# A change to a kernel

A Trainium2 kernel in raw Bass. Each change is traced through the code before it is run; then its result is given, and at the end why.

## The inputs

From the reference program:

~~~python
D_MODEL = 1024
BATCH = 1
SEQ = 256
DEPTH = 1
HEAD_DIM = 64
MIX_WIDTH = D_MODEL
FOX_WIDTH = MIX_WIDTH // 2
SB_WIDTH = MIX_WIDTH - FOX_WIDTH
N_FOX_HEADS = FOX_WIDTH // HEAD_DIM
N_SB_HEADS = SB_WIDTH // HEAD_DIM
IN_PROJ_WIDTH = 3 * FOX_WIDTH + 3 * SB_WIDTH + N_FOX_HEADS
Q_BLOCK = 128
N_MEM = 256
N_XATTN_HEADS = 4
XATTN_HEAD_DIM = D_MODEL // N_XATTN_HEADS
N_GROUPS = 4
EXPERTS_PER_GROUP = 4
N_EXPERTS = N_GROUPS * EXPERTS_PER_GROUP
TOP_K_IN_GROUP = 2
D_FF_EXPERT = D_MODEL // 4
EPS = 1e-6
DEPTH_2 = 2
GRID_W = 64
CTX_LEN = 256
GROUP_W = D_MODEL // N_GROUPS
A_HEADS = GROUP_W // HEAD_DIM
A_KV_HEADS = A_HEADS // 2
A_WINDOW = 128
BLK = 128
CONV_CH = GROUP_W
CONV_K = 31
C_HEADS = GROUP_W // HEAD_DIM
C_QK_DIM = HEAD_DIM // 2
C_V_DIM = HEAD_DIM
D_HEADS = GROUP_W // HEAD_DIM
NA_KH = 8
NA_KW = 16
FFN_HIDDEN = -(-8 * D_MODEL // (3 * 256)) * 256
IN_WIDTH = sum(PROJ_SIZES)
SPLIT_IDX = tuple(int(v) for v in np.cumsum(PROJ_SIZES)[:-1])
def setup_inputs(seed=0):
    out = dict(first_inputs(seed))
    for name, value in second_inputs(seed + 1).items():
        if name != "x":
            out[name + "_2"] = value
    return out
def setup_inputs(seed=0):
    import zlib
    import numpy as np
    out = dict(_drawn_inputs(seed))
    spreads = {}
    factors = {'norm_fox_out': 2.826,
     'norm_sb_out': 2.811,
     'norm_xattn': 8.0,
     'norm_mem': 8.0,
     'norm_ffn': 3.066,
     'b_router_group': 195.369,
     'b_router_expert': 6.523,
     'attn_sink_2': 34.484,
     'conv_b_2': 8.0,
     'conv_ln_g_2': 10.114,
     'conv_ln_b_2': 50.886,
     'diff_lq1_2': 8.0,
     'diff_lk1_2': 8.0,
     'diff_lq2_2': 7.302,
     'diff_lk2_2': 8.0,
     'diff_subln_g_2': 11.863,
     'na_rpb_2': 44.591,
     'norm_final': 7.928,
     'norm2_g_2': 3.949}
    for name, (base, spread) in spreads.items():
        noise = np.random.default_rng([zlib.crc32(name.encode()), seed]).standard_normal(out[name].shape)
        drawn = base * np.exp(spread * noise) if base else spread * noise
        out[name] = __import__('jax').numpy.asarray(drawn.astype(out[name].dtype))
    for name, factor in factors.items():
        out[name] = (out[name] * factor).astype(out[name].dtype)
    return out
~~~

## The kernel

This version passes the check below. Parts that the changes do not touch are left out, as marked.

~~~python
from contextlib import ExitStack
import numpy as np
import concourse.bass as bass
from concourse import mybir
F32 = mybir.dt.float32
F32R = mybir.dt.float32r
BF16 = mybir.dt.bfloat16
ACT = mybir.ActivationFunctionType
ALU = mybir.AluOpType
AX = mybir.AxisListType
P = 128
D = 1024
KC = D // P
S = 256
ST = S // P
# ... lines 16 to 18 left out
HD = 64
X_HEADS = 4
GROUPS, PER_GROUP = 4, 4
EXPERTS = GROUPS * PER_GROUP
D_EXP = 256
# ... lines 24 to 30 stand in the diff
LAST_PASS = [FIRST_PASS[e] + len(RANK_TILES[rank]) - 1 for e, rank in enumerate(EXPERT_RANKS)]
LAST_OF_TILE = [max(p for p, (_, t) in enumerate(PASSES) if t == tile) for tile in range(SLOT_TILES)]
FIRST_OF_TILE = [min(p for p, (_, t) in enumerate(PASSES) if t == tile) for tile in range(SLOT_TILES)]
LAYERS = 2
GRID_W = 64
# ... lines 36 to 42 left out
W_IN2 = 2560
W2_ORDER = [2, 3, 0, 1, 4, 5, 6, 7, 8, 9]
CONV_FROM = 3
VALUES_AT = 8
NEG = -1e30
# ... lines 48 to 53 stand in the diff
HIGH_SLOTS = 3
ACT_EXP_LN = 6
ACT_SILU = 18
ACT_SIGMOID = 2
VEC_ROWS = [("norm_mix", 8), ("norm_xattn", 8), ("norm_mem", 8), ("norm_ffn", 8), ("norm_final", 8),
# ... lines 59 to 93 left out
        at = np.arange(P) % half
# ... lines 95 to 105 left out
    at, off = {}, 0
    for name, a in parts.items():
        at[name] = (off, a.shape[1])
# ... lines 109 to 118 left out
    def mark(self, key, by=1):
        self.n += by
        self.counts[key] = self.n
        return self.sem, by
    def at(self, key):
        return self.sem, self.counts.get(key, 1)
def weight_tiles(a):
    def cut(w, r0, rows, c0, cols):
        return w[r0:r0 + rows, c0:c0 + cols].rearrange("(k p) c -> p k c", p=P)
    tiles = []
    def add(name, w, r0, rows, c0, cols=TILE_C):
        tiles.append((name, cut(w, r0, rows, c0, cols), rows // P, cols))
    def planned(phase, step=0):
        return ADA_PLAN.get((phase, step), [])
    def ada(items):
# ... lines 134 to 138 left out
        for step in range(11):
# ... lines 140 to 146 left out
    for step in range(11):
# ... lines 148 to 150 left out
    for step in range(8):
# ... lines 152 to 157 left out
            tiles.append((("down", PASSES[p - 1][0]), None, D_EXP // P, D))
# ... lines 159 to 163 left out
        for step in range(60):
# ... lines 165 to 183 left out
ADA_PLAN = {}
# ... lines 185 to 189 left out
        for step in steps:
# ... lines 191 to 196 left out
_plan_ada("gap", 7, range(8))
# ... lines 198 to 205 left out
def mixer_program(nc, a, out, counts):
    tiles = weight_tiles(a)
    tile_at = {t[0]: i for i, t in enumerate(tiles)}
    split_names = [t[0] for t in tiles if t[0][0] != "ada"]
    split_at = {n: i for i, n in enumerate(split_names)}
# ... lines 211 to 217 stand in the diff
        held[slot] = name
    first_expert, last_expert = tile_at["gate", 0], tile_at["down", EXPERTS - 1]
    def leaves(r):
        name = tiles[r][0]
        if name[0] in ("gate", "up"):
# ... lines 223 to 230 stand in the diff
    for r, (name, *_) in enumerate(tiles):
        if r == first_expert:
            free_from.update({RAW_SLOTS + i: -0.5 for i in range(MORE_SLOTS)})
        slot = min((i for i in free_from if i < RAW_SLOTS or name[0] in ("gate", "up")), key=lambda i: (free_from[i], i))
        raw_slot.append(slot)
        raw_before.append(held.get(slot))
        free_from[slot], held[slot] = leaves(r), name
    with ExitStack() as ctx:
# ... lines 239 to 262 left out
        work = sb("work", [P, 4096])
# ... lines 264 to 314 left out
        gates = work[:, G0:G0 + 2 * EXPERTS].rearrange("p (t e) -> p t e", t=ST)
# ... lines 316 to 326 left out
        raw_loaded = [signal(f"raw_loaded{i}") for i in range(RAW_SLOTS + MORE_SLOTS)]
# ... lines 328 to 332 left out
        dve_step = signal("dve_step")
        pool_step = signal("pool_step")
# ... lines 335 to 341 left out
        order_ready = signal("order_ready")
# ... lines 343 to 387 left out
        pool_done = signal("pool_done")
# ... lines 389 to 393 left out
        dve_misc = signal("dve_misc")
# ... lines 395 to 441 left out
        def group(name, banks=1):
# ... lines 443 to 472 left out
        for l in range(LAYERS):
            for stream in MIX_STREAMS[l]:
# ... lines 475 to 479 left out
                for h in range(0, 4, 2):
                    for t in range(ST):
                        waiting = []
                        for x in (h, h + 1):
# ... lines 484 to 489 left out
                            mix_units[l].append(dict(subs=subs, parts=parts, now=waiting if x > h else [],
                                                     group=("C", l, stream), last=x == 3 and t == 1))
# ... lines 492 to 587 left out
        class Step:
            def __init__(self, eng, sig):
                self.eng, self.sig = eng, sig
            def ready(self, ins):
                sem, by = self.sig.mark(self.sig.n + 1)
                ins.then_inc(sem, by)
                self.eng.wait_ge(sem, self.sig.n)
# ... lines 595 to 601 left out
        def more_slot(slot):
            i = slot - RAW_SLOTS
            loads = proj[:, i * KC * 2 * S:(i + 1) * KC * 2 * S].rearrange("p (k c) -> p k c", k=KC)
            return loads[:, :, 0:S], (hid_hi, hid_lo)[i][:, :, 0:S]
        def raw_chunks(r):
            slot = raw_slot[r]
            return raw[:, slot, :].rearrange("p (k c) -> p k c", k=KC) if slot < RAW_SLOTS else more_slot(slot)[0]
        def lo_chunks(r):
            slot = raw_slot[r]
            return w_lo[:, slot, :].rearrange("p (k c) -> p k c", k=KC) if slot < RAW_SLOTS else more_slot(slot)[1]
        def load_first_pair(sp):
            for half in range(2):
                for kind in ("gate", "up"):
                    r = tile_at[kind, 0]
                    ks = slice(half * KC // 2, (half + 1) * KC // 2)
                    sem = raw_loaded[raw_slot[r]].mark((kind, 0), 16) if half else first_loaded.mark(kind, 16)
                    sp.dma_start(raw_chunks(r)[:, ks, :], expert_weights(sp, (kind, 0))[:, ks, :]).then_inc(*sem)
        def load_tiles(sp, first, last):
# ... lines 620 to 625 stand in the diff
                    sp.wait_ge(*gathered.at((KC - 1, 1)))
                if name == ("gate", 0):
                    sp.wait_ge(*tile_used.at(raw_before[tile_at["up", 0]]))
                    sp.wait_ge(*order_ready.at("order"))
                    load_first_pair(sp)
                elif name == ("up", 0):
                    pass
                elif name[0] in ("gate", "up"):
                    sp.dma_start(raw_chunks(r), expert_weights(sp, name)).then_inc(*loaded.mark(name, 16))
                else:
                    dst = raw[:, slot, 0:k * cols].rearrange("p (k c) -> p k c", k=k)
                    if name[0] == "down":
                        sp.dma_start(dst, expert_weights(sp, name)).then_inc(*loaded.mark(name, 16))
                    elif name[0] == "win2" and name[2] == 0:
                        for h in range(4):
                            c0 = (h % 2) * P + (h // 2) * HD
                            sp.dma_start(dst[:, :, c0:c0 + HD], view[:, :, h * HD:(h + 1) * HD])\
                              .then_inc(*loaded.mark(name, 16))
                    else:
                        sp.dma_start(dst, view).then_inc(*loaded.mark(name, 16))
# ... lines 646 to 655 left out
        def act_feed(act, name, ahead=2):
            for i in range(act_fed[0], feed_end(name, ahead)):
# ... lines 658 to 660 left out
                act.wait_ge(*raw_loaded[raw_slot[r]].at(name))
# ... lines 662 to 708 left out
        def pe_mixed(pe, l):
# ... lines 710 to 717 left out
            for m in (1, 0):
                cs = slice(m * P, (m + 1) * P)
                for i, c in enumerate(MIXED_CHUNKS[l]):
                    if m == 1 and c == 6:
                        pe.wait_ge(*dve_out.at(("group", ("D", l, 0))))
# ... lines 723 to 763 left out
        def pe_ada(pe, names, step=0):
            for name in names:
                b = ADA_BATCH[name]
                members = ADA_BATCHES[b]["names"]
                i = members.index(name)
                r = tile_at["ada", *name]
                pe.wait_ge(*raw_loaded[raw_slot[r]].at(("ada", *name)))
                if i == 0 and b > 0:
                    pe.wait_ge(*ada_done.at(b - 1))
                w = raw_chunks(r)
                for c in range(KC):
                    part = c % ADA_PARTS
                    last = pe.matmul(ada_sum(b, slice(part * ADA_ROWS, (part + 1) * ADA_ROWS)),
                                     cond[:, c, C0 - 2 * i:C0 - 2 * i + ADA_ROWS], w[:, c, :],
                                     start=i == 0 and c < ADA_PARTS, stop=ends_batch(name) and c >= KC - ADA_PARTS,
                                     skip_group_check=True)
                last.then_inc(*tile_used.mark(("ada", *name)))
                if ends_batch(name):
                    ada_turn_left.append((b, step))
# ... lines 783 to 790 left out
        def act_ada(act, names):
            for name in names:
                if ends_batch(name):
                    b = ADA_BATCH[name]
                    act.wait_ge(*tile_used.at(("ada", *name)))
                    if b > 0:
                        act.wait_ge(*ada_turned.at(b - 1))
                    act.activation(ada_sums, ada_sum(b), ACT.Copy).then_inc(*ada_copied.mark(b))
        def dve_ada(dve, names):
            for name in names:
                if ends_batch(name):
# ... lines 802 to 806 left out
                    dve.tensor_tensor(mod[:, l, 2 * j:2 * (j + n), :].rearrange("p (i m) s -> p m i s", m=2),
                                      ada_columns(b).rearrange("p m (i s) -> p m i s", s=2),
                                      bias.unsqueeze(3).broadcast_to([P, 2, n, 2]), ALU.add).then_inc(*ada_done.mark(b))
        def ada_planned(phase, step=0):
            return ADA_PLAN.get((phase, step), [])
        def act_norm_squares(act, name, after, parts=(0, 1)):
# ... lines 813 to 926 left out
        def wide(name):
            kind, l = name
            w = S if name in (("n1", 0), ("n2", 1)) else 2 * S
            order = [(0,), (1,)] if name == ("n1", 1) else [(0, 1)] if w > S else [(0,)]
# ... lines 931 to 1076 left out
        def pe_attention(pe, units, fill):
            ring, first = score_ring(units[0]), units[0]["s"][0]
            for i in range(len(units) + 3):
                if i < len(units):
# ... lines 1081 to 1088 left out
                    for n in range(len(unit["subs"][0]["extra"])):
                        for s, sc in zip(unit["s"], unit["subs"]):
                            left, right, c0, width = sc["extra"][n]
# ... lines 1092 to 1106 left out
                if i >= 3 and units[i - 3]["now"]:
# ... lines 1108 to 1110 left out
                    if g["no"] >= g["banks"]:
                        emptied = by_no[g["no"] - g["banks"]]
                        pe.wait_ge(*act_out.at(("group", emptied)))
                        if emptied[0] in ("cross", "A", "D"):
                            pe.wait_ge(*dve_out.at(("group", emptied)))
# ... lines 1116 to 1151 left out
        def dve_attention(dve, units, fill=lambda i: None):
            own = Step(dve, dve_step)
            for i in range(len(units) + 3):
# ... lines 1155 to 1185 left out
                if i >= 3 and units[i - 3]["last"] and units[i - 3]["group"][0] in ("cross", "A", "D"):
                    g = units[i - 3]["group"]
                    dve.wait_ge(*act_out.at(("group", g)))
                    hi, lo, o = group_target(g)
                    dve.tensor_tensor(lo, o, hi.bitcast(F32), ALU.subtract).then_inc(*dve_out.mark(("group", g)))
                fill(i)
        def group_target(g):
            o = bank[groups[g]["bank"]][:, :].rearrange("p (c t) -> p c t", c=2)
            if g[0] == "cross":
                c0, t0 = 2 * g[1], 0
            else:
                c0, t0 = {"A": 0, "D": 6}[g[0]], g[2] * S
            return xn_hi[:, c0:c0 + 2, t0:t0 + S], xn_lo[:, c0:c0 + 2, t0:t0 + S], o
        def act_group_out(act, g):
            if g[0] == "fox":
                act.activation(aux[:, 2 * g[1]:2 * g[1] + 2, :], bank[groups[g]["bank"]][:, :], ACT.Copy)\
                   .then_inc(*act_out.mark(("group", g)))
            elif g[0] == "C":
                act.wait_ge(*xn_ready.at(("subln", 0, 1) if g[1:] == (0, 0) else ("n1", g[1])))
                act.activation(sq[:, 6:8, :], bank[groups[g]["bank"]][:, :], ACT.Copy)\
                   .then_inc(*act_out.mark(("group", g)))
            else:
                hi, _, o = group_target(g)
                act.activation(hi, o, ACT.Copy).then_inc(*act_out.mark(("group", g)))
        PAIRS = FOX_H // 2
        def pe_stick(pe, fill):
            for i in range(PAIRS + 2):
# ... lines 1213 to 1223 left out
                if 1 <= i < PAIRS + 1:
                    for h in (2 * i - 2, 2 * i - 1):
                        z, sp = z_bank(h), sb_sp(h)
# ... lines 1227 to 1348 left out
        def plan_subln(l, step, s, turn):
# ... lines 1350 to 1353 left out
            def squares(act):
                act.wait_ge(*act_out.at(("group", ("C", l, s))))
# ... lines 1356 to 1384 left out
            def low(dve):
                dve.wait_ge(*xhi_ready.at((name, 0)))
                dve.tensor_tensor(lo, y, hi.bitcast(F32), ALU.subtract).then_inc(*xn_ready.mark(name))
# ... lines 1388 to 1395 left out
        def plan_layernorm(l, step):
# ... lines 1397 to 1399 left out
            columns = wide_r[:, 0:blocks], wide_t[:, 0:blocks]
# ... lines 1401 to 1454 left out
            def low(dve):
                dve.wait_ge(*xhi_ready.at(name))
                dve.tensor_tensor(lo, d, hi.bitcast(F32), ALU.subtract).then_inc(*xn_ready.mark(name))
# ... lines 1458 to 1478 left out
        def act_tile(act, name):
# ... lines 1480 to 1482 left out
            one = pair[0][:, :]
# ... lines 1484 to 1551 left out
        def act_silu(act, gate, i, n):
            act.wait_ge(*tile_used.at(gate))
# ... lines 1554 to 1559 left out
            last.then_inc(*act_out.mark(gate))
# ... lines 1561 to 1567 left out
        def act_hidden_high(act, key, i, n, before=None):
# ... lines 1569 to 1579 left out
        def dve_gated(dve, up, key, n):
            dve.wait_ge(*act_out.at((up[0].replace("up", "gate"),) + up[1:]))
            dve.wait_ge(*tile_used.at(up))
            dve.wait_ge(*act_misc.at(("hidden", key - 2) if key >= EXPERTS + 2 else ("expert hidden", key - 2 + len(PASSES) - EXPERTS)))
# ... lines 1584 to 1587 left out
            last.then_inc(*dve_out.mark(up))
        EARLY = 4
# ... lines 1590 to 1593 left out
        HIDDEN_SLOTS = 4
        def hidden_slot(p):
            c0 = 2 * (p % HIDDEN_SLOTS)
# ... lines 1597 to 1615 left out
        def act_pair_high(act, e, half):
            if e == 0 and half == 0:
                act.wait_ge(*first_loaded.at("up"))
                for n in pair_names(0):
                    act.wait_ge(*tile_used.at(high_before[n]))
            else:
                for n in pair_names(e):
                    act.wait_ge(*raw_loaded[raw_slot[tile_at[n]]].at(n))
            if e > 0:
                act.wait_ge(*(tile_used.at(("gate", e - 1)) if half else pair_half_used.at(e - 1)))
# ... lines 1626 to 1633 left out
        def pe_pair(pe, p, chunks):
            e, tile = PASSES[p]
            x_hi, x_lo = slot_rows(tile)
            o = expert_bank(p)[:, :].rearrange("p (m f) -> p m f", m=2)
            for c in chunks:
                if c == 0 and p == 0:
                    pe.wait_ge(*gathered_high.at(KC - 1))
                    pe.wait_ge(*gathered_low.at(KC - 1))
                if c % EARLY == 0 and p == FIRST_PASS[e]:
                    pe.wait_ge(*pair_lo_ready.at((e, c // EARLY)))
                cols = slice(c * TILE_C, (c + 1) * TILE_C)
                hi, lo = w_hi[:, 0:2, cols], side_by_side(w_lo, pair_slots(e), cols)
                pe.matmul(o, x_hi[:, c, :], hi, start=c == 0, stop=False, skip_group_check=True)
                if lo is None:
                    for m, n in enumerate(pair_names(e)):
                        pe.matmul(o[:, m, :], x_hi[:, c, :], lo_chunks(tile_at[n])[:, c, :], start=False, stop=False,
                                  skip_group_check=True)
                else:
                    pe.matmul(o, x_hi[:, c, :], lo, start=False, stop=False, skip_group_check=True)
                last = pe.matmul(o, x_lo[:, c, :], hi, start=False, stop=c == KC - 1, skip_group_check=True)
                if c == EARLY - 1 and p == LAST_PASS[e]:
                    last.then_inc(*pair_half_used.mark(e))
                if c == KC - 1:
                    last.then_inc(*tile_used.mark(("pair", p)))
                    if p == LAST_PASS[e]:
                        tile_used.counts["gate", e] = tile_used.counts["up", e] = tile_used.n
# ... lines 1660 to 1667 left out
        def act_expert_silu(act, p):
            tile = PASSES[p][1]
            act.wait_ge(*tile_used.at(("pair", p)))
            if p == 0:
                act.wait_ge(*slot_gates_ready.at("gates"))
            if p >= 2:
                act.wait_ge(*dve_misc.at(("expert gated", p - 2)))
            act.activation(expert_silu(p), expert_bank(p)[:, 0:TILE_C], ACT.Silu,
                           scale=slot_gates[:, tile, EXPERTS:EXPERTS + 1]).then_inc(*act_out.mark(("gate", p)))
        def dve_expert_gated(dve, p):
            tile, column = PASSES[p][1], gate_column(p)
            dve.wait_ge(*act_out.at(("gate", p)))
# ... lines 1680 to 1682 left out
        def act_expert_hidden(act, p):
            act.wait_ge(*hidden_turned.at(p))
            if p >= HIDDEN_SLOTS:
                act.wait_ge(*tile_used.at(("down pass", p - HIDDEN_SLOTS)))
            act.activation(hidden_slot(p)[0], turned_hidden(p), ACT.Copy).then_inc(*act_misc.mark(("expert hidden", p)))
        def dve_expert_hidden(dve, p):
            dve.wait_ge(*act_misc.at(("expert hidden", p)))
            hi, lo = hidden_slot(p)
            dve.tensor_tensor(lo, turned_hidden(p), hi.bitcast(F32), ALU.subtract).then_inc(*dve_misc.mark(("expert hidden", p)))
        def pe_down(pe, p, between=lambda: None):
# ... lines 1693 to 1713 left out
            last.then_inc(*tile_used.mark(("down pass", p)))
# ... lines 1715 to 1730 left out
        def pe_picks_turned(pe):
            pe.wait_ge(*slot_gates_ready.at("gates"))
# ... lines 1733 to 1748 left out
        def pe_scatter_early(pe):
# ... lines 1750 to 1753 left out
            last.then_inc(*scattered.mark("early"))
# ... lines 1755 to 1783 left out
        def pe_gather(pe):
            pe.wait_ge(*rows_high.at(3))
            pe.wait_ge(*rows_low.at(3))
            pe.wait_ge(*dve_misc.at("pick slots"))
            for c in range(KC):
                for i, v in enumerate((hid_hi, hid_lo)):
                    n = 2 * c + i
                    if c >= 3:
                        pe.wait_ge(*(gathered_low if i else gathered_high).at(c - 3))
                    for t in range(ST):
# ... lines 1794 to 1801 stand in the diff
                act.activation(hid_hi[:, c, S:S + P], src[:, S:SLOTS], ACT.Copy).then_inc(*gathered_high.mark(c))
        def dve_gathered(dve):
            for c in range(KC):
                src = gather_bank(2 * c + 1)
# ... lines 1806 to 1808 left out
        scratch = work[:, 3072:3072 + 400]
        R = lambda a, n, inner: scratch[:, a - 128:a - 128 + n].rearrange("p (t x) -> p t x", t=ST)
        logits = scratch[:, 0:40].rearrange("p (t x) -> p t x", t=ST)
        g_exp, g_max, g_sum = R(170, 8, 1), scratch[:, 40:42], scratch[:, 58:60]
        e_diff, e_exp = scratch[:, 288:290], scratch[:, 290:292]
        token_new = scratch[:, 320:322]
        token_rstd, bias_all = scratch[:, 298:300], scratch[:, 300:320]
        order_scratch = work[:, 1024:2048]
        below, ranks = order_scratch[:, 4:20], order_scratch[:, 20:24]
        in_rank, rank_parts = order_scratch[:, 24:40], order_scratch[:, 40:56]
        rank_group = order_scratch[:, 56:60]
        order = order_scratch[:, 60:64].bitcast(mybir.dt.int32)
        count_keys, count_parts = order_scratch[:, 0:4], order_scratch[:, 64:80]
        rank_counts, rank_base = order_scratch[:, 80:84], order_scratch[:, 84:88]
        base_parts, group_base = order_scratch[:, 88:104], order_scratch[:, 104:108]
        places, token_slot = order_scratch[:, 108:116], order_scratch[:, 116:118]
        rank_terms, token_rank = order_scratch[:, 120:152], order_scratch[:, 152:160]
        own_gates, gate_columns = order_scratch[:, 160:168], order_scratch[:, 168:202]
        slot_gates = order_scratch[:, 208:208 + SLOT_TILES * (EXPERTS + 1)].rearrange("p (i e) -> p i e", i=SLOT_TILES)
        group_ones = R(200, 8, 1)
# ... lines 1829 to 1835 stand in the diff
            act.activation(e_exp, e_diff, ACT.Exp).then_inc(*act_misc.mark("expert exp"))
        def token_wide(v, n):
            return v.unsqueeze(2).broadcast_to([P, ST, n])
        def first_of_max(dve, own, v, top, n, rank, score, best, onehot):
            own.ready(dve.tensor_tensor(score, v, token_wide(top, n), ALU.is_equal))
            own.ready(dve.tensor_tensor(score, score, const(rank).unsqueeze(1).broadcast_to([P, ST, n]), ALU.mult))
            own.ready(dve.tensor_reduce(best, score, AX.X, ALU.max))
            return dve.tensor_tensor(onehot, score, token_wide(best, n), ALU.is_equal)
        def dve_router_groups(dve):
            own = Step(dve, dve_step)
# ... lines 1846 to 1848 left out
            for t in range(ST):
                ins = dve.scalar_tensor_tensor(out=logits[:, t, :], in0=bank[6][:, t * 20:t * 20 + 20],
                                               scalar=token_rstd[:, t:t + 1], in1=bias_all, op0=ALU.mult, op1=ALU.add)
            own.ready(ins)
            lg = logits[:, :, 0:GROUPS]
            own.ready(dve.tensor_reduce(g_max, lg, AX.X, ALU.max))
            first_of_max(dve, own, lg, g_max, GROUPS, "rank_g", R(190, 8, 1), scratch[:, 70:72], group_ones)\
                .then_inc(*dve_misc.mark("group one"))
        def pe_counts(pe):
            pe.wait_ge(*dve_misc.at("group one"))
# ... lines 1859 to 1864 left out
        def dve_slots(dve):
# ... lines 1866 to 1868 left out
            down = lambda v: v.unsqueeze(2).broadcast_to([P, GROUPS, GROUPS])
# ... lines 1870 to 1874 left out
            own.ready(dve.tensor_reduce(ranks, square(below), AX.X, ALU.add))
            own.ready(dve.tensor_tensor(square(in_rank), along(ranks), down(rank_const), ALU.is_equal))
            own.ready(dve.tensor_tensor(square(rank_parts), square(in_rank), along(rank_const), ALU.mult))
            own.ready(dve.tensor_reduce(rank_group, square(rank_parts), AX.X, ALU.add))
            dve.tensor_scalar(order, rank_group, -1.0, float(GROUPS), ALU.mult, ALU.add).then_inc(*order_ready.mark("order"))
            own.ready(dve.tensor_tensor(square(count_parts), square(in_rank), along(TOTALS), ALU.mult))
            own.ready(dve.tensor_reduce(rank_counts, square(count_parts), AX.X, ALU.add))
            dve.tensor_scalar(rank_base[:, 1:2], rank_counts[:, 0:1], -1.0, float(P), ALU.mult, ALU.max)
            own.ready(dve.tensor_scalar(rank_base[:, 3:4], rank_counts[:, 2:3], -1.0, float(S), ALU.mult, ALU.add))
            own.ready(dve.tensor_tensor(square(base_parts), in_rank.rearrange("p (r g) -> p g r", r=GROUPS), along(rank_base),
                                        ALU.mult))
            own.ready(dve.tensor_reduce(group_base, square(base_parts), AX.X, ALU.add))
            by_token = lambda v: v.rearrange("p (t g) -> p t g", t=ST)
            own.ready(dve.tensor_tensor(by_token(places), group_base.unsqueeze(1).broadcast_to([P, ST, GROUPS]),
                                        by_token(COUNTS), ALU.subtract))
            own.ready(dve.tensor_tensor(by_token(places), by_token(places), group_ones, ALU.mult))
            own.ready(dve.tensor_reduce(token_slot, by_token(places), AX.X, ALU.add))
# ... lines 1892 to 1947 stand in the diff
                    last = pe.matmul(SLOT_GATES[:, tile * n:(tile + 1) * n],
                                     pick_slots[:, t, tile * P:(tile + 1) * P].bitcast(F32), gate_columns[:, t * n:(t + 1) * n],
                                     start=tile == t == 0, stop=t == ST - 1, skip_group_check=True)
            last.then_inc(*counted.mark("gates"))
        def dve_slot_gates(dve):
            dve.wait_ge(*counted.at("gates"))
            dve.tensor_copy(slot_gates, SLOT_GATES.rearrange("p (i e) -> p i e", i=SLOT_TILES))\
               .then_inc(*slot_gates_ready.mark("gates"))
# ... lines 1956 to 1959 left out
        def pe_router_chunks(pe, c0):
            if c0 == 0:
                pe.wait_ge(*dve_misc.at("router weights"))
            pe.wait_ge(*dve_out.at(("xo", c0 // 2)))
# ... lines 1964 to 1973 left out
        def pe_forget(pe):
            pe.wait_ge(*pool_done.at("wf"))
# ... lines 1976 to 1985 left out
        def dve_forget(dve):
            own = Step(dve, dve_step)
            dve.wait_ge(*act_misc.at("forget"))
            dve.wait_ge(*pool_done.at("constants"))
# ... lines 1990 to 2026 left out
        def dve_glu(dve, l):
            ns, n = (2, 2 * S) if l == 0 else (1, S)
            dve.wait_ge(*act_misc.at(("glu", l)))
            dve.wait_ge(*pool_done.at(("pads", l)))
# ... lines 2031 to 2180 left out
        def act_tables(act, which):
            act.add_instruction(mybir.InstLoadActFuncSet(name=nc.get_next_instruction_name(), act_func_set_id=which,
                                                         ins=[], outs=[]))
# ... lines 2184 to 2187 left out
        def _(sp):
# ... lines 2189 to 2193 left out
            sp.wait_ge(*nat_loaded.at("x"))
            load_tiles(sp, 1, 2)
            sp.wait_ge(*nat_half_loaded.at("x"))
            load_tiles(sp, 2, RAW_SLOTS)
            sp.dma_start(cst[:, FIRST_CONST:], a["constants"][:, FIRST_CONST:]).then_inc(*cst_rest_loaded.mark("cst", 16))
            for i, (n, loaded) in enumerate((("mem", nat1_loaded), ("ctx_2", nat2_loaded))):
                sp.dma_start(nat[:, 1 + i], a[n][0].rearrange("(t p) d -> p t d", p=P)).then_inc(*loaded.mark(n[0:3], 16))
            load_tiles(sp, RAW_SLOTS, len(tiles))
            for t in range(ST):
                for h in range(2):
                    sp.wait_ge(*(act_misc, dve_misc)[h].at(("output", t)))
                    sp.dma_start(out[0, t * P:(t + 1) * P, h * 512:(h + 1) * 512], output(t, h))\
                      .then_inc(*out_stored.mark(("output", t, h), 16))
            sp.wait_ge(*out_stored.at(("output", ST - 1, 1)))
        @block.gpsimd
        def _(pool):
            own = Step(pool, pool_step)
            own.ready(pool.memset(rows[:, :, :], 0.0))
            pool.memset(cond[:, :, :], 0.0).then_inc(*pool_done.mark("cond"))
# ... lines 2213 to 2218 left out
            pool.memset(cT[:, :, :], 0.0).then_inc(*pool_done.mark("constants"))
            load_vectors(pool, rows2_loaded, VEC_ROWS[:6])
            pool.wait_ge(*raw_loaded[raw_slot[tile_at["win", 1]]].at(("win", 1)))
            pool.wait_ge(*pool_done.at("constants"))
# ... lines 2223 to 2232 left out
            pool.dma_start(wr[:, :, 0:GROUPS], a["w_router_group"][0].rearrange("(k p) c -> p k c", p=P))\
                .then_inc(*setup_loaded.mark("wr1", 16))
            pool.dma_start(wr[:, :, GROUPS:], a["w_router_expert"][0].rearrange("(k p) c -> p k c", p=P))\
                .then_inc(*setup_loaded.mark("wr2", 16))
            pool.dma_start(bias_row[:, 0:GROUPS], a["b_router_group"][:, :]).then_inc(*setup_loaded.mark("br1", 16))
            pool.dma_start(bias_row[:, GROUPS:], a["b_router_expert"][:, :]).then_inc(*setup_loaded.mark("br2", 16))
            setup_loaded.counts["all"] = setup_loaded.n
# ... lines 2240 to 2245 stand in the diff
                for h in range(4):
                    for t in range(ST):
                        for half in range(2):
                            r = 2 * t + half
# ... lines 2250 to 2258 left out
                pool.memset(conv_in[:, :, :, :], 0.0).then_inc(*pool_done.mark(("pads", l)))
                pool.wait_ge(*bias_loaded.at((l, 3, 1, 1)))
                v = aux[:, :, :].rearrange("p u (r c) -> p (u r) c", r=4)
                pool.tensor_tensor(v, v, const("columns").unsqueeze(1).broadcast_to([P, 32, GRID_W]), ALU.add)\
                    .then_inc(*pool_done.mark(("bias", l)))
# ... lines 2264 to 2266 left out
        def _(pe):
            zeros = cond[:, :, :].rearrange("p k c -> p (k c)")
            pe.wait_ge(*pool_done.at("cond"))
# ... lines 2270 to 2291 left out
            pe.wait_ge(*act_out.at(("group", ("fox", 1))))
# ... lines 2293 to 2310 left out
            pe_attention(pe, cross_units, lambda i: pe_ada(pe, ada_planned("cross", i), i))
            pe.wait_ge(*dve_out.at(("group", ("cross", 3))))
# ... lines 2313 to 2317 left out
            pe_ada(pe, ada_planned("gap", 0))
            pe_router_chunks(pe, KC - 2)
            pe_ada(pe, ada_planned("gap", 1))
            pe_token_moment(pe)
            pe_rows_turned(pe, 3)
# ... lines 2323 to 2352 stand in the diff
                    pe_down(pe, p - 1)
            pe_scatter_last(pe)
            pe_final_moments(pe)
            pe_ada(pe, ada_planned(("norm", "n1", 0)))
            pe.wait_ge(*xn_ready.at(("n1", 0, 1)))
            for l in range(LAYERS):
# ... lines 2359 to 2365 left out
                for place, j in list(enumerate(W2_ORDER))[2:]:
# ... lines 2367 to 2369 left out
                    if place == 3:
                        pe.wait_ge(*ada_done.at(ada_batch(*ada_planned(("norm", "n1", l), 3 * l)[-1])))
# ... lines 2372 to 2378 left out
                pe.wait_ge(*pool_done.at(("bias", l)))
# ... lines 2380 to 2421 left out
        def _(act):
# ... lines 2423 to 2430 left out
            act.wait_ge(*pool_step.at(1))
# ... lines 2432 to 2434 left out
            act.wait_ge(*pool_done.at("constants"))
# ... lines 2436 to 2476 left out
            act.wait_ge(*dve_misc.at("lambda sums"))
            act.activation(lexp, lsum, ACT.Exp).then_inc(*act_misc.mark("lambda"))
            def cross_fill(act, i):
                act_ada(act, ada_planned("cross", i - 1))
# ... lines 2481 to 2483 left out
            for j in range(4):
                act_feed(act, ("xo", j), min(2, 3 - j))
                act_late(act, ("ffn",), j, ("xo", j))
                if j > 0:
# ... lines 2488 to 2501 stand in the diff
                if p < len(PASSES):
                    e = PASSES[p][0]
# ... lines 2504 to 2510 stand in the diff
                    act_expert_silu(act, p)
                    if follows:
                        act_pair_high(act, follows, 1)
# ... lines 2514 to 2525 stand in the diff
                    if p == LAST_OF_TILE[tile] + 2:
                        act_y_high(act, tile)
            act_feed(act, ("down", EXPERTS - 1), 2)
            act_y_high(act, 2)
            act_tables(act, ACT_EXP_LN)
# ... lines 2531 to 2535 left out
            for l in range(LAYERS):
                if l == 1:
                    act_wide_guess(act, ("n1", 1))
                    act_ada(act, ada_planned(("norm", "n1", 1), 3))
# ... lines 2540 to 2589 left out
        def _(dve):
# ... lines 2591 to 2617 left out
            dve.wait_ge(*pool_done.at("constants"))
# ... lines 2619 to 2639 left out
            ins.then_inc(*dve_misc.mark("lambda sums"))
# ... lines 2641 to 2673 left out
            def cross_fill(dve, i):
                dve_ada(dve, ada_planned("cross", i - 2))
# ... lines 2676 to 2684 left out
                if j > 0:
                    dve_rows_low(dve, j - 1)
            for r, base in ((0, 0.0), (2, float(S))):
                own.ready(dve.memset(rank_base[:, r:r + 1], base))
# ... lines 2689 to 2703 stand in the diff
                if p < len(PASSES):
                    e = PASSES[p][0]
# ... lines 2706 to 2712 stand in the diff
                        dve_pair_low(dve, follows, 1)
                    if p == FIRST_PASS[e] and e > 0:
                        dve_fed[0] = split_at["down", e]
                        dve_feed(dve, ("down", e), 1 if e == EXPERTS - 1 else 0)
# ... lines 2717 to 2725 stand in the diff
                        dve_y_low(dve, tile)
            dve_y_low(dve, 2)
            for i in range(4):
                x = xT[:, 2 * i:2 * i + 2, 0:S]
# ... lines 2730 to 2732 left out
            for l in range(LAYERS):
# ... lines 2734 to 2737 left out
                for place, j in enumerate(W2_ORDER):
                    dve_tiles(dve, [("win2", l, j)], False)
                    if place == 2:
                        dve_ada(dve, ada_planned(("norm", "n1", l), 3 * l))
# ... lines 2742 to 2808 left out
~~~

## The check

Each version is built for the chip and then run in the instruction-level simulator with its race detector on. The run must end, and the outputs must be finite and agree with the reference within bounds. A version can fail by a data race, a semaphore race, a deadlock, NaN or inf, wrong values, a read of memory that it has not written, or a refusal by the build. The simulator fills memory that was never written with NaN and refuses most reads of bytes that still belong to an earlier tile.

## Change 1, to the kernel above

~~~diff
--- before.py
+++ after.py
@@ -24,7 +24,7 @@
 SLOT_TILES = 3
 SLOTS = SLOT_TILES * P
 RANK_TILES = ((0, 1), (1,), (2,), (2,))
-EXPERT_RANKS = (0, 1, 0, 2, 0, 3, 0, 1, 2, 1, 3, 1, 2, 3, 2, 3)
+EXPERT_RANKS = (0, 1, 1, 0, 2, 2, 0, 1, 1, 0, 2, 2, 3, 3, 3, 3)
 EXPERT_AT = [(rank, EXPERT_RANKS[:e].count(rank)) for e, rank in enumerate(EXPERT_RANKS)]
 PASSES = [(e, tile) for e, rank in enumerate(EXPERT_RANKS) for tile in RANK_TILES[rank]]
 FIRST_PASS = [[e for e, _ in PASSES].index(e) for e in range(len(EXPERT_RANKS))]
@@ -48,6 +48,7 @@
 MASKED = -2.0 ** 100
 RAW_SLOTS = 5
 MORE_SLOTS = 2
+LOADS_AHEAD = 3
 ADA_ROWS = 32
 ADA_MOST = 8
 ADA_PARTS = P // ADA_ROWS
@@ -211,7 +212,7 @@
     high_slot, high_before, n, held = {}, {}, 0, {}
     for name in split_names:
         if name[0] in ("gate", "up", "down"):
-            slot, n = ("gate", "up", "down").index(name[0]), 0
+            slot, n = ("gate", "up", "down").index(name[0]) if name != ("down", EXPERTS - 1) else 0, 1
         else:
             slot, n = n % HIGH_SLOTS, n + 1
         high_slot[name], high_before[name] = slot, held.get(slot)
@@ -223,8 +224,6 @@
             return LAST_PASS[name[1]] + 0.6
         if name[0] == "down":
             return LAST_PASS[name[1]] + 2
-        if ("ada",) + ADA_PLAN["gap", 7][0] == name:
-            return 1.8
         return r - first_expert - 1 if r < first_expert else len(PASSES) + r - last_expert
     raw_slot, raw_before, held = [], [], {}
     free_from = {i: i - len(tiles) for i in range(RAW_SLOTS)}
@@ -620,6 +619,8 @@
             for r, (name, view, k, cols) in list(enumerate(tiles))[first:last]:
                 slot = raw_slot[r]
                 loaded = raw_loaded[slot]
+                if first_expert + LOADS_AHEAD <= r <= last_expert:
+                    sp.wait_ge(*raw_loaded[raw_slot[r - LOADS_AHEAD]].at(tiles[r - LOADS_AHEAD][0]))
                 if raw_before[r]:
                     sp.wait_ge(*tile_used.at(raw_before[r]))
                 elif slot >= RAW_SLOTS:
@@ -1794,8 +1795,8 @@
                         rows = v[:, t * 4 + c // 2, (c % 2) * P:(c % 2 + 1) * P]
                         last = pe.matmul(gather_bank(n), rows, pick_slots[:, t, :], start=t == 0, stop=t == 1)
                     last.then_inc(*gathered.mark((c, i)))
-        def act_gathered(act):
-            for c in range(KC):
+        def act_gathered(act, c0, c1):
+            for c in range(c0, c1):
                 src = gather_bank(2 * c)
                 act.wait_ge(*gathered.at((c, 0)))
                 act.activation(xn_hi[:, c, 0:S], src[:, 0:S], ACT.Copy)
@@ -1829,7 +1830,7 @@
         COUNTS, TOTALS = bank[6][:, 72:80], bank[6][:, 80:84]
         SLOT_GATES = bank[6][:, 128:128 + SLOT_TILES * (EXPERTS + 1)]
         def act_router_groups(act):
-            act.wait_ge(*dve_misc.at("group logits"))
+            act.wait_ge(*pool_done.at("group logits"))
             act.activation(g_exp, g_exp, ACT.Exp).then_inc(*act_misc.mark("group exp"))
         def act_router_experts(act):
             act.wait_ge(*dve_misc.at("expert logits"))
@@ -1892,56 +1893,66 @@
             for t in range(ST):
                 ins = dve.tensor_scalar(pick_slots[:, t, :], const("slot_numbers"), token_slot[:, t:t + 1], None, ALU.is_equal)
             ins.then_inc(*dve_misc.mark("pick slots"))
-        def dve_router_experts(dve):
+        e_one, e_two = R(284, 32, 1), R(384, 32, 1)
+        e_in, e_rest, e_score = R(216, 32, 1), R(316, 32, 1), R(250, 32, 1)
+        m1, m2 = scratch[:, 120:122], scratch[:, 220:222]
+        w1, w2, total = scratch[:, 294:296], scratch[:, 296:298], scratch[:, 292:294]
+        def dve_router_first(dve):
             own = Step(dve, dve_step)
-            lg, le = logits[:, :, 0:GROUPS], logits[:, :, GROUPS:]
-            dve.tensor_tensor(g_exp, lg, token_wide(g_max, GROUPS), ALU.subtract).then_inc(*dve_misc.mark("group logits"))
-            e_one, e_two = R(284, 32, 1), R(384, 32, 1)
             pen = R(208, 8, 1)
+            dve.wait_ge(*dve_misc.at("group one"))
             own.ready(dve.tensor_scalar(pen, group_ones, -1.0, -NEG, ALU.add, ALU.mult))
-            inner = scratch[:, 88:120].rearrange("p (t g x) -> p t g x", t=ST, g=GROUPS)
-            own.ready(dve.tensor_tensor(inner, le.rearrange("p t (g x) -> p t g x", g=GROUPS),
+            own.ready(dve.tensor_tensor(e_in.rearrange("p t (g x) -> p t g x", g=GROUPS),
+                                        logits[:, :, GROUPS:].rearrange("p t (g x) -> p t g x", g=GROUPS),
                                         pen.unsqueeze(3).broadcast_to([P, ST, GROUPS, PER_GROUP]), ALU.add))
-            e_in = R(216, 32, 1)
-            m1, m2 = scratch[:, 120:122], scratch[:, 220:222]
             own.ready(dve.tensor_reduce(m1, e_in, AX.X, ALU.max))
-            own.ready(first_of_max(dve, own, e_in, m1, EXPERTS, "rank_e", R(250, 32, 1), scratch[:, 154:156], e_one))
-            rest = scratch[:, 188:220]
-            own.ready(dve.scalar_tensor_tensor(out=rest, in0=scratch[:, 156:188], scalar=2 * NEG, in1=scratch[:, 88:120],
-                                               op0=ALU.mult, op1=ALU.add))
-            own.ready(dve.tensor_reduce(m2, R(316, 32, 1), AX.X, ALU.max))
-            own.ready(first_of_max(dve, own, R(316, 32, 1), m2, EXPERTS, "rank_e", R(350, 32, 1), scratch[:, 254:256], e_two))
+        def dve_router_second(dve):
+            own = Step(dve, dve_step)
+            own.ready(first_of_max(dve, own, e_in, m1, EXPERTS, "rank_e", e_score, scratch[:, 154:156], e_one))
+            own.ready(dve.scalar_tensor_tensor(out=e_rest, in0=e_one, scalar=2 * NEG, in1=e_in, op0=ALU.mult, op1=ALU.add))
+            own.ready(dve.tensor_reduce(m2, e_rest, AX.X, ALU.max))
             dve.tensor_tensor(e_diff, m2, m1, ALU.subtract).then_inc(*dve_misc.mark("expert logits"))
-        def dve_router_gates(dve):
+            own.ready(first_of_max(dve, own, e_rest, m2, EXPERTS, "rank_e", R(350, 32, 1), scratch[:, 254:256], e_two))
+        def dve_router_shares(dve):
             own = Step(dve, dve_step)
-            tt = lambda o, x, y, op: own.ready(dve.tensor_tensor(o, x, y, op))
-            e_one, e_two = R(284, 32, 1), R(384, 32, 1)
             dve.wait_ge(*act_misc.at("group exp"))
             own.ready(dve.tensor_reduce(g_sum, g_exp, AX.X, ALU.add))
-            w1, w2, total = scratch[:, 294:296], scratch[:, 296:298], scratch[:, 292:294]
             dve.wait_ge(*act_misc.at("expert exp"))
-            own.ready(dve.tensor_scalar(total, e_exp, 1.0, None, ALU.add))
-            tt(total, total, g_sum, ALU.mult)
+            own.ready(dve.scalar_tensor_tensor(out=total, in0=e_exp, scalar=1.0, in1=g_sum, op0=ALU.add, op1=ALU.mult))
             own.ready(dve.reciprocal(w1, total))
-            tt(w1, w1, token_rstd, ALU.mult)
-            tt(w2, w1, e_exp, ALU.mult)
+            own.ready(dve.tensor_tensor(w1, w1, token_rstd, ALU.mult))
+            dve.tensor_tensor(w2, w1, e_exp, ALU.mult).then_inc(*dve_misc.mark("shares"))
+        def pool_router(pool):
+            own = Step(pool, pool_step)
+            tt = lambda o, x, y, op: own.ready(pool.tensor_tensor(o, x, y, op))
+            pool.wait_ge(*dve_misc.at("group one"))
+            pool.tensor_tensor(g_exp, logits[:, :, 0:GROUPS], token_wide(g_max, GROUPS), ALU.subtract)\
+                .then_inc(*pool_done.mark("group logits"))
+            columns = gate_columns.rearrange("p (t e) -> p t e", t=ST)
+            own.ready(pool.tensor_copy(columns[:, :, EXPERTS], token_rstd))
+            pool.wait_ge(*order_ready.at("order"))
+            terms = rank_terms.rearrange("p (t r g) -> p t r g", t=ST, r=GROUPS)
+            tt(terms, group_ones.unsqueeze(2).broadcast_to([P, ST, GROUPS, GROUPS]),
+               in_rank.rearrange("p (r g) -> p r g", r=GROUPS).unsqueeze(1).broadcast_to([P, ST, GROUPS, GROUPS]), ALU.mult)
+            sums = order_scratch[:, 264:264 + 2 * ST * GROUPS]
+            rank_sums = sums.rearrange("p (t r g) -> p t r g", t=ST, g=2)
+            tt(rank_sums, terms[:, :, :, 0:2], terms[:, :, :, 2:4], ALU.add)
+            rank_by_token = token_rank.rearrange("p (t r) -> p t r", t=ST)
+            tt(rank_by_token.unsqueeze(3), rank_sums[:, :, :, 0:1], rank_sums[:, :, :, 1:2], ALU.add)
+            pool.wait_ge(*dve_misc.at("shares"))
             tt(e_one, e_one, token_wide(w1, EXPERTS), ALU.mult)
             tt(e_two, e_two, token_wide(w2, EXPERTS), ALU.mult)
             tt(gates, e_one, e_two, ALU.add)
+            pair_sums = sums.rearrange("p (t x) -> p t x", t=ST)
+            tt(pair_sums, gates[:, :, 0:8], gates[:, :, 8:16], ALU.add)
             own_by_token = own_gates.rearrange("p (t x) -> p t x", t=ST)
-            own.ready(dve.tensor_reduce(own_by_token, gates.rearrange("p t (g x) -> p t x g", g=GROUPS), AX.X, ALU.add))
-            terms = rank_terms.rearrange("p (t r g) -> p t r g", t=ST, r=GROUPS)
-            tt(terms, group_ones.unsqueeze(2).broadcast_to([P, ST, GROUPS, GROUPS]),
-               in_rank.rearrange("p (r g) -> p r g", r=GROUPS).unsqueeze(1).broadcast_to([P, ST, GROUPS, GROUPS]), ALU.mult)
-            rank_by_token = token_rank.rearrange("p (t r) -> p t r", t=ST)
-            own.ready(dve.tensor_reduce(rank_by_token, terms, AX.X, ALU.add))
-            columns = gate_columns.rearrange("p (t e) -> p t e", t=ST)
-            dve.tensor_tensor(columns[:, :, 0:EXPERTS].rearrange("p t (r x) -> p t r x", r=GROUPS),
-                              rank_by_token.unsqueeze(3).broadcast_to([P, ST, GROUPS, PER_GROUP]),
-                              own_by_token.unsqueeze(2).broadcast_to([P, ST, GROUPS, PER_GROUP]), ALU.mult)
-            dve.tensor_copy(columns[:, :, EXPERTS], token_rstd).then_inc(*dve_misc.mark("gate columns"))
+            tt(own_by_token, pair_sums[:, :, 0:4], pair_sums[:, :, 4:8], ALU.add)
+            pool.tensor_tensor(columns[:, :, 0:EXPERTS].rearrange("p t (r x) -> p t r x", r=GROUPS),
+                               rank_by_token.unsqueeze(3).broadcast_to([P, ST, GROUPS, PER_GROUP]),
+                               own_by_token.unsqueeze(2).broadcast_to([P, ST, GROUPS, PER_GROUP]), ALU.mult)\
+                .then_inc(*pool_done.mark("gate columns"))
         def pe_slot_gates(pe):
-            pe.wait_ge(*dve_misc.at("gate columns"))
+            pe.wait_ge(*pool_done.at("gate columns"))
             n = EXPERTS + 1
             for tile in range(SLOT_TILES):
                 for t in range(ST):
@@ -2240,6 +2251,7 @@
             pool.wait_ge(*wf_loaded.at("all"))
             pool.tensor_copy(wf[:, :, HD:F_ROWS], wf[:, :, 0:FOX_H]).then_inc(*pool_done.mark("wf"))
             pool_stick(pool)
+            pool_router(pool)
             for l in range(LAYERS):
                 if l == 1:
                     pool.wait_ge(*scores_ready.at(last_d_unit))
@@ -2323,30 +2335,29 @@
             for step in range(2, 5):
                 pe_ada(pe, ada_planned("gap", step), step)
             pe_counts(pe)
-            pe_gather(pe)
             for step in range(5, 7):
                 pe_ada(pe, ada_planned("gap", step), step)
+            pe_gather(pe)
+            pe_ada(pe, ada_planned("gap", 7), 7)
             for p in range(len(PASSES) + 1):
-                early = KC if p == 1 else EARLY
                 if p < len(PASSES):
-                    pe_pair(pe, p, range(early))
-                if p == 1:
-                    pe_slot_gates(pe)
-                    pe_ada(pe, ada_planned("gap", 7), 7)
+                    pe_pair(pe, p, range(EARLY))
                 if 0 < p < len(PASSES):
                     pe_hidden_turned(pe, p - 1)
-                if p == 2:
+                if p == 1:
                     pe_ada_turn_left(pe, 7)
-                if p == 4:
+                if p == 5:
                     pe.wait_ge(*ada_done.at(ada_batch(*ada_planned("gap", 7)[-1])))
                     pe_norm(pe, ("n1", 0, 1))
-                if p == 5:
+                if p == 6:
                     pe.wait_ge(*rstd_ready.at(("n1", 0, 1)))
                     pe_picks_turned(pe)
                 if p == len(PASSES) - 1:
                     pe_scatter_early(pe)
                 if p < len(PASSES):
-                    pe_pair(pe, p, range(early, KC))
+                    pe_pair(pe, p, range(EARLY, KC))
+                if p == 0:
+                    pe_slot_gates(pe)
                 if p == len(PASSES) - 1:
                     pe_down(pe, p - 1, lambda: pe_hidden_turned(pe, len(PASSES) - 1))
                 elif p > 0:
@@ -2488,14 +2499,17 @@
                     act_rows_high(act, j - 1)
             act_columns_guess(act, ("ffn",), token_moment, token_rstd)
             act_rows_high(act, 3)
-            act_gathered(act)
+            act_gathered(act, 0, 2)
+            act_router_groups(act)
+            act_gathered(act, 2, KC)
             act_pair_high(act, 0, 0)
+            act_router_experts(act)
             act_pair_high(act, 0, 1)
-            act_router_groups(act)
+            act_tables(act, ACT_SILU)
+            for step in range(8):
+                act_ada(act, ada_planned("gap", step))
             act_fed[0] = split_at["down", 0]
             act_feed(act, ("down", 0), 0)
-            act_router_experts(act)
-            act_tables(act, ACT_SILU)
             for p in range(len(PASSES) + 1):
                 if p > 0:
                     act_expert_hidden(act, p - 1)
@@ -2504,7 +2518,7 @@
                     follows = e + 1 if p == LAST_PASS[e] and e < EXPERTS - 1 else None
                     if follows:
                         act_pair_high(act, follows, 0)
-                    if p == 4:
+                    if p == 5:
                         act_tables(act, ACT_EXP_LN)
                         act_guess(act, ("n1", 0, 1), CONTEXT_MOMENT)
                         act_tables(act, ACT_SILU)
@@ -2514,12 +2528,9 @@
                     if p == FIRST_PASS[e] and e > 0:
                         act_fed[0] = split_at["down", e]
                         act_feed(act, ("down", e), 1 if e == EXPERTS - 1 else 0)
-                if p == 0:
-                    for step in range(8):
-                        act_ada(act, ada_planned("gap", step))
-                if p == 1:
+                if p == 3:
                     act_norm_squares(act, ("n1", 0, 1), [])
-                if p == 5:
+                if p == 6:
                     act_picks(act)
                     act_norm_high(act, ("n1", 0, 1))
                 for tile in range(2):
@@ -2689,15 +2700,16 @@
             dve_columns_rstd(dve, ("ffn",), token_moment, token_rstd, token_new)
             dve_router_groups(dve)
             dve_rows_low(dve, 3)
+            dve_router_first(dve)
             dve_slots(dve)
             dve_gathered(dve)
+            dve_router_second(dve)
             dve_pair_low(dve, 0, 0)
+            dve_router_shares(dve)
             dve_pair_low(dve, 0, 1)
-            dve_router_experts(dve)
+            dve_slot_gates(dve)
             dve_fed[0] = split_at["down", 0]
             dve_feed(dve, ("down", 0), 0)
-            dve_router_gates(dve)
-            dve_slot_gates(dve)
             for p in range(len(PASSES) + 1):
                 if p > 0:
                     dve_expert_hidden(dve, p - 1)
@@ -2706,7 +2718,7 @@
                     follows = e + 1 if p == LAST_PASS[e] and e < EXPERTS - 1 else None
                     if follows:
                         dve_pair_low(dve, follows, 0)
-                    if p == 4:
+                    if p == 5:
                         dve_norm_scale(dve, ("n1", 0, 1))
                     dve_expert_gated(dve, p)
                     if follows:
@@ -2717,9 +2729,10 @@
                 if p == 2:
                     for step in range(8):
                         dve_ada(dve, ada_planned("gap", step))
+                if p == 4:
                     amps(0, 0)
                     dve_norm_sum(dve, ("n1", 0, 1))
-                if p == 5:
+                if p == 6:
                     dve_norm_low(dve, ("n1", 0, 1))
                 for tile in range(2):
                     if p == LAST_OF_TILE[tile] + 2:
~~~

### Trace

1. Hunks in order.
 - `EXPERT_RANKS` reordered; PASSES, FIRST/LAST_PASS and FIRST/LAST_OF_TILE follow.
 - `LOADS_AHEAD = 3` added.
 - `high_slot` of ("down", 15) becomes 0, and `n` restarts at 1.
 - The special `leaves` value 1.8 for the gap 7 ada tile goes; raw slots follow.
 - `load_tiles` gains a wait on `raw_loaded` of tile r-3.
 - `act_gathered` is split in two; `act_router_groups` waits on `pool_done`.
 - The router is split into DVE first/second/shares and `pool_router`; `sums` is new at order_scratch 264:280.
 - `pe_slot_gates` waits on `pool_done`; Pool calls `pool_router` before the bias loads.
 - PE, ACT and DVE main orders change; ada, norm and picks move to other p.

2. Passes by hand. Each rank occurs four times: rank 0 at e 0,3,6,9; rank 1 at 1,2,7,8; rank 2 at 4,5,10,11; rank 3 at 12..15. Passes: p0 (0,0), p1 (0,1), p2 (1,1), p3 (2,1), p4 (3,0), p5 (3,1), p6 (4,2), p7 (5,2), p8/9 e6, p10, p11, p12/13 e9, p14..p19 for e10..15. The total is 20. FIRST_OF_TILE is 0,1,6 (was 0,1,5); LAST_OF_TILE is 12,13,19. y_high runs at p 14 and 15, after down 12 and 13 (PE iterations 13 and 14), and `pe_scatter_early` stays at 19. Picks at p=6 precede down pass 6 at p=7, as p=5 preceded 6 before. Tile ordering closes.

3. High slots. `slot, n = (index if ... else 0), 1`: the conditional covers slot only. Down 15 takes slot 0, whose holder is gate 15. That use is set by `tile_used.counts["gate", e] = ... tile_used.n` at pass 19, and ACT feeds down 15 after `act_expert_silu(act, 19)`, which waits for the pair. The next tile takes slot 1 (up 15, also used), then 2 (down 14), then 0. The body of `pe_down` is left out, so whether it reads through `high_slot` is not visible; nothing printed contradicts it.

4. Could raw slots deadlock? The exact tile order is partly hidden. Taking gate, up, down per expert: gate0 and up0 take the oldest slots, down0 the next, gate1/up1 the last two raw slots, down1 gate0's slot (1.6), gate2/up2 the two extra ones, down2 up0's slot, gate3/up3 those of gate1/up1, down3 that of down0 (3), gate4/up4 the extra ones, down4 that of down1, gate5 that of down2. Gate5 is wanted by ACT at p=6; down2 is used on PE at iteration 4. Middle trips close.
 In the single-pass run 14..19, gate e+1 is needed at LAST_PASS[e], and the holders older than down e are gone by then: down e-1 is used in PE iteration LAST_PASS[e] from an ACT hidden that precedes the pair-high. With this order there is no cycle.

5. New sp wait: can the r-3 load fail to arrive? sp issued it earlier in its own order. For r-3 = ("gate",0), `load_first_pair` marks `raw_loaded` in its second half under key `(kind, 0)`. So the key exists, and a reused slot only has a larger value. The reload waits for use of the old tile, so increments do not mix. Closed.

6. Pool reads. `logits`: DVE completes the write with `own.ready(ins)`; `g_max` likewise; `group_ones` carries "group one". Pool waits for "group one". `token_rstd` was read by DVE before that mark. `in_rank` is completed before "order", and Pool waits for it. `e_one`/`e_two` are completed by `own.ready` in `dve_router_second`, before "shares"; w1 is ready and w2 carries "shares". Each Pool step is readied, which meets the Trainium skill's warning (GPSIMD reference) that consecutive Pool instructions do not order the cores; the unreadied `g_exp` output is not read by Pool.

7. Offsets: pen 80:88, e_in 88:120, m1 120:122, e_score 122:154, best 154:156, e_one 156:188, e_rest 188:220, m2 220:222, score 222:254, best 254:256, e_two 256:288, e_diff 288, e_exp 290, total 292, w1 294, w2 296, rstd 298. Disjoint. slot_gates ends at 208+51=259, so `sums` 264:280 is free in the printed layout. gate_columns 168:202 is written by Pool right after "group one"; DVE has already memset `rank_base` in the same region. Other users of work 1024:2048 are left out.

8. Arithmetic. rank sum: terms[0:2]+terms[2:4], then the two added, gives the sum over g with r=4 and t=2. Gates: index g*4+x; [0:8]+[8:16] pairs g with g+2, then [0:4]+[4:8] finishes the sum over g. `total` = (e_exp+1)*g_sum. Same values up to fp32 add order. All operands are SBUF and the shapes agree. The ops on Pool are subtract, mult, add and copy. Closed.

9. Start-up order. PE gather c=3 needs gathered_high(0), made by ACT before `act_router_groups`; that waits for Pool, which waits only for "group one", issued before gather. ACT then drains c=2..7. DVE second marks "expert logits"; ACT reaches it after pair_high(0,0), whose load needs order_ready from `dve_slots`. The exp feeds shares, Pool, `pe_slot_gates` after pair 0, then DVE's copy. pair_lo(0,1) is issued after shares and does not depend on slot gates. No cycle.

10. Gap 7 ada before pass 0: does `ada_done.at(b - 1)` wait on DVE's p=2 work? Formerly PE issued it in iteration 1, before pair 2, while DVE marks after `dve_expert_gated(dve, 2)`; such a wait would already have hung, so either i>0 or the older batch ended before the gap. ACT copies before its loop, after tile_used of gap 7, which no longer needs a pass. PE turns at p=1, DVE consumes at p=2, and PE asks for ada_done at p=5. Closed.

11. Norm chain: squares at ACT p=3, DVE sum at the end of p=4, PE norm at p=5 after hidden_turned(4), guess and scale at p=5, rstd wait at p=6, picks at PE p=6 and ACT p=6. Pass 5 is a LAST_PASS as 4 was, so the pair-half waits keep their shape. The parity of these slots against `turned_hidden` and `expert_bank` shifts by one; the bank maps are left out, so a bank clash cannot be shown or excluded.

12. PSUM bank 6: slot gates overwrite columns 128:179 with start, clearing bits only. Logits and counts were read by DVE before "pick slots", and gather waits for that. Silu 0 waits for `slot_gates_ready`, so hidden_turned(0) and the ada turn come after DVE's read. Closed.

13. Pool's bias and pads work now sits behind `pool_router`. Nothing the router needs waits on ("bias", 0); its printed consumer is in the layer loop. ACT tables: both Exps precede `act_tables(act, ACT_SILU)`; the gap copies come after it, and copy is in every set by the Trainium skill (ScalarE page). Closed.

14. Weighing: no printed line gives a fault. The riskiest new access is Pool's read of e_one, e_two, w1 and w2 from DVE, closed by the `own.ready` steps and `pool.wait_ge(*dve_misc.at("shares"))`. The residue is hidden bank parity and early use of gate_columns. The forecast is a pass.

Verdict before the run: it passes the check (chance of passing: 76 in 100).

### Result

The version passed the check. It also gave the right result on a Trainium2 chip.

## Why change 1 passed

A near version failed with a data race:

~~~text
RaceCondition: Single-core race (core 0)
READ(work) without proper synchronization with prior op WRITE(work) which is DVE instruction #259, but this READ is only synchronized with DVE instructions through #258.
Prior Instruction I-13605 : DVE TensorTensor wait:S[dve_step]>=68 out=[dt.float32@work_set+3144:[[4096, 128], [1, 8]]] in=[dt.float32@work_set+3134:[[4096, 128], [1, 8]], dt.float32@work_set+3142:[[4096, 128], [1, 2], [0, 4]]] op=AluOpType.is_equal  update:S[dve_misc]++1
[cut]
~~~

From that version to this one:

~~~diff
--- before.py
+++ after.py
@@ -1901,4 +1901,5 @@
             own = Step(dve, dve_step)
             pen = R(208, 8, 1)
+            dve.wait_ge(*dve_misc.at("group one"))
             own.ready(dve.tensor_scalar(pen, group_ones, -1.0, -NEG, ALU.add, ALU.mult))
             own.ready(dve.tensor_tensor(e_in.rearrange("p t (g x) -> p t g x", g=GROUPS),
~~~

The easiest place to break was the first read of `group_ones` on its own engine. `dve_router_groups` ends with an unreadied `first_of_max(...)` that only marks "group one". `dve_router_first`, now called ahead of `dve_slots`, reads `group_ones` to form `pen`. The added `dve.wait_ge(*dve_misc.at("group one"))` holds it.

The near version lacked that line alone. Its message names the write: `is_equal` with output at 3144, which is 3072 + 72, eight floats wide, hence `group_ones`, updating `dve_misc`. The READ is known through DVE instruction #258, the write is #259. The reading instruction is not named; likely it is the `pen` `tensor_scalar`.

The rule is in the message, and in the Trainium skill's VectorE page: program order alone does not make a same-engine read after write safe. That page also says one intervening DVE op removed the stale read it measured. `dve_rows_low(dve, 3)` stands between here, so damage on a chip is unclear, not run for the near version.

In the earlier kernel the `pen` read came after `dve_slots`. Likely a wait there on the counts, which `pe_counts` makes only after "group one", protected it; those lines are left out.

The trace in hindsight. The forecast was right, but the closest risk was not closed. Step 6 decided the handoff to Pool and checked "Pool waits for "group one"", yet never asked how DVE's own read in `dve_router_first` was ordered; step 14 then named a different access as riskiest. Step 6 also says "Each Pool step is readied" and excepts only the `g_exp` subtract; the last `gate_columns` multiply is not readied either. Both carry `pool_done` marks instead, and no later Pool router step reads either output. The recounts hold: 20 passes, LAST_OF_TILE 12, 13, 19, scratch offsets, `slot_gates` ending at 259. Steps 3, 4, 7, 10 and 11 rested partly on left-out lines; the result settles their doubts about high slots, tile order, early `gate_columns` and bank parity for this check.

To carry over. When a block is moved earlier on VectorE, past a block that waited on another engine, check for each operand whose last DVE writer only marks a semaphore that a wait covering that write, or an explicit drain, still stands on VectorE between the writer and the reader.
